# Double-width weight-part tiles and a Winograd seven-product feed-forward that carries its running sums in PSUM

A Trainium2 kernel in Tile, reviewed for correctness before it was run.

## The reference

~~~python
import jax
import jax.numpy as jnp
from jax import lax
import numpy as np
D_MODEL = 1024
BATCH = 1
SEQ = 512
DEPTH = 2
N_A_LAYERS = DEPTH // 2
N_B_LAYERS = DEPTH - N_A_LAYERS
HEAD_DIM = 64
MIX_WIDTH = D_MODEL
MEM_HEADS = 4
MEM_WIDTH = MEM_HEADS * HEAD_DIM
MAIN_WIDTH = MIX_WIDTH - MEM_WIDTH
CHUNK = 128
A_GROUPS = 6
A_GROUP_DIM = MAIN_WIDTH // A_GROUPS
FOX_HEADS = MAIN_WIDTH // HEAD_DIM
Q_BLOCK = 128
N_MEM = 256
D_FF = -(-8 * D_MODEL // (3 * 256)) * 256
RMS_EPS = 1e-6
LN_EPS = 1e-5
FORGET_BIAS = 4.0
kernel_name = "yoco_gmlp_fox_memory_hybrid"
def rmsnorm(x, g):
    xf = x.astype(jnp.float32)
    y = xf * lax.rsqrt(jnp.mean(xf * xf, axis=-1, keepdims=True) + RMS_EPS)
    return (y * g.astype(jnp.float32)).astype(x.dtype)
def layernorm(x, g, b):
    xf = x.astype(jnp.float32)
    mu = jnp.mean(xf, axis=-1, keepdims=True)
    xc = xf - mu
    y = xc * lax.rsqrt(jnp.mean(xc * xc, axis=-1, keepdims=True) + LN_EPS)
    return (y * g.astype(jnp.float32) + b.astype(jnp.float32)).astype(x.dtype)
def memory_attention(q_mem, mem_n, w_mem_kv):
    B, S, _ = q_mem.shape
    M = mem_n.shape[1]
    k, v = jnp.split(mem_n @ w_mem_kv, 2, axis=-1)
    q = q_mem.reshape(B, S, MEM_HEADS, HEAD_DIM)
    k = k.reshape(B, M, MEM_HEADS, HEAD_DIM)
    v = v.reshape(B, M, MEM_HEADS, HEAD_DIM)
    logits = jnp.einsum('bshd,bmhd->bhsm', q, k).astype(jnp.float32) * (HEAD_DIM ** -0.5)
    p = jax.nn.softmax(logits, axis=-1).astype(v.dtype)
    o = jnp.einsum('bhsm,bmhd->bshd', p, v)
    return o.reshape(B, S, MEM_WIDTH)
def chunked_spatial_gating(u, v, w_s, b_s, ln_g, ln_b):
    B, S, _ = u.shape
    u = jax.nn.gelu(u)
    v = layernorm(jax.nn.gelu(v), ln_g, ln_b)
    nc = S // CHUNK
    vc = v.reshape(B, nc, CHUNK, A_GROUPS, A_GROUP_DIM)
    mask = jnp.tril(jnp.ones((CHUNK, CHUNK), dtype=bool))
    w = jnp.where(mask[None], w_s, jnp.zeros((), w_s.dtype))
    s = jnp.einsum('gts,bcsgd->bctgd', w, vc) + b_s.T[None, None, :, :, None]
    return u * s.reshape(B, S, MAIN_WIDTH)
def forgetting_attention(q, k, v, log_f):
    B, S, H, Dh = q.shape
    c = jnp.cumsum(log_f, axis=1)
    cT = c.transpose(0, 2, 1)
    nb = S // Q_BLOCK
    qb = q.reshape(B, nb, Q_BLOCK, H, Dh).transpose(1, 0, 2, 3, 4)
    cb = cT.reshape(B, H, nb, Q_BLOCK).transpose(2, 0, 1, 3)
    kpos = jnp.arange(S)
    scale = Dh ** -0.5
    def block(args):
        i, qi, ci = args
        qpos = i * Q_BLOCK + jnp.arange(Q_BLOCK)
        logits = jnp.einsum('bthd,bshd->bhts', qi, k).astype(jnp.float32) * scale
        logits = logits + ci[..., :, None] - cT[..., None, :]
        mask = kpos[None, :] <= qpos[:, None]
        logits = jnp.where(mask, logits, -jnp.inf)
        p = jax.nn.softmax(logits, axis=-1).astype(v.dtype)
        return jnp.einsum('bhts,bshd->bthd', p, v)
    o = lax.map(block, (jnp.arange(nb), qb, cb))
    return o.transpose(1, 0, 2, 3, 4).reshape(B, S, H * Dh)
def setup_inputs(seed: int = 0) -> dict:
    key = jax.random.key(seed)
    ks = jax.random.split(key, 24)
    f32 = jnp.float32
    def dense(k, shape, fan_in):
        return jax.random.normal(k, shape, f32) * (fan_in ** -0.5)
    def gain(k, shape):
        return 1.0 + 0.05 * jax.random.normal(k, shape, f32)
    x = jax.random.normal(ks[0], (BATCH, SEQ, D_MODEL), f32)
    mem = jax.random.normal(ks[1], (BATCH, N_MEM, D_MODEL), f32)
    w_shared_kv = jnp.concatenate([
        dense(ks[19], (D_MODEL, 2 * MAIN_WIDTH), D_MODEL),
        0.1 * dense(ks[20], (D_MODEL, FOX_HEADS), D_MODEL)], axis=-1)
    return {
        'x': x,
        'mem': mem,
        'ln_mix_pre': gain(ks[2], (DEPTH, D_MODEL)),
        'ln_mix_post': gain(ks[3], (DEPTH, D_MODEL)),
        'ln_ffn_pre': gain(ks[4], (DEPTH, D_MODEL)),
        'ln_ffn_post': gain(ks[5], (DEPTH, D_MODEL)),
        'ln_mem': gain(ks[6], (DEPTH, D_MODEL)),
        'w_mem_kv': dense(ks[7], (DEPTH, D_MODEL, 2 * MEM_WIDTH), D_MODEL),
        'w_out': dense(ks[8], (DEPTH, MIX_WIDTH, D_MODEL), MIX_WIDTH),
        'w_ffn_gate': dense(ks[9], (DEPTH, D_MODEL, D_FF), D_MODEL),
        'w_ffn_up': dense(ks[10], (DEPTH, D_MODEL, D_FF), D_MODEL),
        'w_ffn_down': dense(ks[11], (DEPTH, D_FF, D_MODEL), D_FF),
        'w_in_a': dense(ks[12], (N_A_LAYERS, D_MODEL, 2 * MAIN_WIDTH + MEM_WIDTH), D_MODEL),
        'w_spatial': dense(ks[13], (N_A_LAYERS, A_GROUPS, CHUNK, CHUNK), CHUNK),
        'b_spatial': 1.0 + 0.05 * jax.random.normal(ks[14], (N_A_LAYERS, A_GROUPS, CHUNK), f32),
        'ln_v_g': gain(ks[15], (N_A_LAYERS, MAIN_WIDTH)),
        'ln_v_b': 0.02 * jax.random.normal(ks[16], (N_A_LAYERS, MAIN_WIDTH), f32),
        'ln_shared': gain(ks[17], (D_MODEL,)),
        'w_shared_kv': w_shared_kv,
        'b_forget': FORGET_BIAS + 0.1 * jax.random.normal(ks[18], (FOX_HEADS,), f32),
        'w_in_b': dense(ks[21], (N_B_LAYERS, D_MODEL, MAIN_WIDTH + MEM_WIDTH), D_MODEL),
    }
def reference(x, mem, ln_mix_pre, ln_mix_post, ln_ffn_pre, ln_ffn_post, ln_mem,
              w_mem_kv, w_out, w_ffn_gate, w_ffn_up, w_ffn_down, w_in_a,
              w_spatial, b_spatial, ln_v_g, ln_v_b, ln_shared, w_shared_kv,
              b_forget, w_in_b):
    B, S, _ = x.shape
    h = x
    k_s = v_s = log_f_s = None
    for layer in range(DEPTH):
        a = rmsnorm(h, ln_mix_pre[layer])
        mem_n = rmsnorm(mem, ln_mem[layer])
        if layer < N_A_LAYERS:
            proj = a @ w_in_a[layer]
            u = proj[..., :MAIN_WIDTH]
            v = proj[..., MAIN_WIDTH:2 * MAIN_WIDTH]
            q_mem = proj[..., 2 * MAIN_WIDTH:]
            main = chunked_spatial_gating(u, v, w_spatial[layer], b_spatial[layer],
                                          ln_v_g[layer], ln_v_b[layer])
        else:
            if layer == N_A_LAYERS:
                s_in = rmsnorm(h, ln_shared)
                kvf = s_in @ w_shared_kv
                k_s = kvf[..., :MAIN_WIDTH].reshape(B, S, FOX_HEADS, HEAD_DIM)
                v_s = kvf[..., MAIN_WIDTH:2 * MAIN_WIDTH].reshape(B, S, FOX_HEADS, HEAD_DIM)
                log_f_s = jax.nn.log_sigmoid(kvf[..., 2 * MAIN_WIDTH:].astype(jnp.float32)
                                             + b_forget.astype(jnp.float32))
            proj = a @ w_in_b[layer - N_A_LAYERS]
            q = proj[..., :MAIN_WIDTH].reshape(B, S, FOX_HEADS, HEAD_DIM)
            q_mem = proj[..., MAIN_WIDTH:]
            main = forgetting_attention(q, k_s, v_s, log_f_s)
        mixed = jnp.concatenate([main, memory_attention(q_mem, mem_n, w_mem_kv[layer])], axis=-1)
        h = h + rmsnorm(mixed @ w_out[layer], ln_mix_post[layer])
        f = rmsnorm(h, ln_ffn_pre[layer])
        f = (jax.nn.silu(f @ w_ffn_gate[layer]) * (f @ w_ffn_up[layer])) @ w_ffn_down[layer]
        h = h + rmsnorm(f, ln_ffn_post[layer])
    return h
_drawn_inputs = setup_inputs
def setup_inputs(seed=0):
    import zlib
    import numpy as np
    out = dict(_drawn_inputs(seed))
    spreads = {}
    factors = {'ln_mem': 5.18,
     'ln_v_b': 5.969,
     'b_forget': 28.472,
     'b_spatial': 2.788,
     'ln_v_g': 4.021,
     'ln_shared': 8.0}
    for name, (base, spread) in spreads.items():
        noise = np.random.default_rng([zlib.crc32(name.encode()), seed]).standard_normal(out[name].shape)
        drawn = base * np.exp(spread * noise) if base else spread * noise
        out[name] = jnp.asarray(drawn.astype(out[name].dtype))
    for name, factor in factors.items():
        out[name] = (out[name] * factor).astype(out[name].dtype)
    return out
~~~

## The kernel before

This version passed the check below.

Parts that the change does not touch are left out, as marked.

~~~python
from contextlib import ExitStack
import concourse.bass as bass
import concourse.tile as tile
from concourse import mybir
from concourse._compat import with_exitstack
F32 = mybir.dt.float32
F32R = mybir.dt.float32r
BF16 = mybir.dt.bfloat16
AF = mybir.ActivationFunctionType
ALU = mybir.AluOpType
AX = mybir.AxisListType
PSUM = bass.MemoryType.PSUM
P = 128
T = 512
D = 1024
KT = 8
TB = T // P
NMEM = 256
MAIN = 768
NG = 6
HID = 22
HEADS = 12
MH = 4
RMS_EPS = 1e-6
LN_EPS = 1e-5
NEG = -1.0e30
G_MIX_PRE, G_MIX_POST, G_FFN_PRE, G_FFN_POST, G_MEM, G_SHARED = 0, 2, 4, 6, 8, 10
HALVES = ((0, 256), (256, 512))
FULL = (0, 512)
ORDER = (6, 7, 0, 1, 2, 3, 4, 5)
@with_exitstack
def hybrid(ctx: ExitStack, tc: tile.TileContext, i: dict, out: bass.AP):
    nc = tc.nc
    cp = ctx.enter_context(tc.tile_pool(name="const", bufs=1))
    ap = ctx.enter_context(tc.tile_pool(name="acts", bufs=36))
    yp = ctx.enter_context(tc.tile_pool(name="plain", bufs=12))
    tp = ctx.enter_context(tc.tile_pool(name="temps", bufs=4))
    wp = ctx.enter_context(tc.tile_pool(name="weights", bufs=4))
    sp = ctx.enter_context(tc.tile_pool(name="small", bufs=8))
    pp = ctx.enter_context(tc.tile_pool(name="psum", bufs=3, space=PSUM))
# ... lines 41 to 45 left out
    def act(s, dt=F32R, shape=(P, T)):
        return ap.tile(list(shape), dt, tag="a", name=name(s))
    def plain(s, shape=(P, T), dt=F32):
        return yp.tile(list(shape), dt, tag="y", name=name(s))
    def prob(s, shape=(P, T)):
        return tp.tile(list(shape), F32, tag="p", name=name(s), bufs=6)
    def temp(s, shape=(P, T), tag="t", bufs=4, dt=F32):
        return tp.tile(list(shape), dt, tag=tag, name=name(s), bufs=bufs)
    def small(s, n=4, dt=F32):
        return sp.tile([P, n], dt, tag=f"s{n}", name=name(s))
    def ps(tag, shape=(P, T), s="ps"):
        return pp.tile(list(shape), F32, tag=tag, name=name(s), bufs=2 if tag == "tr" else 3)
    V, A, PE, G = nc.vector, nc.scalar, nc.tensor, nc.gpsimd
# ... lines 59 to 62 left out
    def idle(n, t, behind=None):
        def run():
            o = ps("tr", s="idle")
            for _ in range(n):
                PE.matmul(o, t[:, :P], t, start=True, stop=True)
        if behind is None:
            return run()
        with tc.issue_after(behind.ins):
            run()
    zero = zeros()
    idle(10, zero)
    gains = cp.tile([P, 11 * 8 + 8], F32, name="gains")
# ... lines 75 to 78 left out
    ident = cp.tile([P, P], F32, name="ident")
    tmp = temp("ones")
    V.memset(tmp, 1.0)
    G.affine_select(out=ident, in_=tmp[:, :P], pattern=[[1, P]], compare_op=ALU.is_equal,
                    fill=0.0, base=0, channel_multiplier=-1)
    tri = cp.tile([P, T], F32R, name="tri")
    G.affine_select(out=tri, in_=tmp, pattern=[[1, T]], compare_op=ALU.is_ge,
                    fill=0.0, base=0, channel_multiplier=-1)
    ident_b = cp.tile([P, P], BF16, name="ident_b")
    V.tensor_copy(ident_b, ident)
    neg_f = temp("neg_f")
    V.memset(neg_f, 0.0)
    G.affine_select(out=neg_f[:, :P], in_=neg_f[:, :P], pattern=[[-1, P]], compare_op=ALU.is_ge,
                    fill=NEG, base=0, channel_multiplier=1)
    neg = cp.tile([P, P], BF16, name="neg")
    V.tensor_copy(neg, neg_f[:, :P])
    avg = cp.tile([P, 1], F32, name="avg")
    V.memset(avg, 1.0 / D)
    mhalf = cp.tile([P, 4], F32, name="mhalf")
    V.memset(mhalf, -0.5)
    rms_eps = cp.tile([P, 1], F32, name="rms_eps")
    V.memset(rms_eps, RMS_EPS)
    early = cp.tile([P, 1], F32, name="early")
    A.activation(early, avg, AF.Copy, scale=2.0)
    def pair_of_parts(n=512, aside=False):
        if aside:
            return act("whi"), act("wlo")
        return (wp.tile([P, 512], F32R, tag="hi", name=name("whi"), bufs=8)[:, :n],
                wp.tile([P, 512], F32R, tag="lo", name=name("wlo"), bufs=8)[:, :n])
    def cut(pair, w):
        return [(pair[0][:, d : d + w], pair[1][:, d : d + w]) for d in range(0, pair[0].shape[1], w)]
    def loaded(src):
        raw = wp.tile([P, 1024], F32, tag="raw", name=name("raw"), bufs=4)
        last_load[0] = nc.sync.dma_start(raw, src)
        return raw
    def prepared(src, shape, eng=None):
        raw = wp.tile([P, 1024], F32, tag="raw", name=name("raw"), bufs=4)
        n = shape[0] * shape[1]
        dst = raw[:, :n].rearrange("p (a b) -> p a b", a=src.shape[1]) if len(src.shape) == 3 else raw[:, :n]
        last_load[0] = nc.sync.dma_start(dst, src)
        return weight_parts(raw, shape, eng)
    def weight_parts(raw, shape, eng=None):
        n = shape[0] * shape[1]
        parts = []
        for d in range(0, n, 512):
            pair = pair_of_parts(min(512, n - d))
            split(raw[:, d : min(d + 512, n)], *pair, eng)
            parts += cut(pair, shape[1])
        return parts
    def moving_pair(src, aside=False):
        raw = wp.tile([P, 1024], F32, tag="raw", name=name("raw"), bufs=4)
        last_load[0] = nc.sync.dma_start(raw.rearrange("p (m c) -> p m c", m=4), src)
        four = raw.rearrange("p (m k c) -> p m k c", m=4, k=2)
        parts = []
        for x in range(2):
            hi, lo = (t.rearrange("p (m c) -> p m c", m=4) for t in pair_of_parts(aside=aside))
            split(four[:, :, x, :], hi, lo)
            parts.append((hi, lo))
        return parts
    def out_weights(layer, kp, dh, aside=False):
        return moving_pair(i["w_out"][layer, 4 * dh : 4 * dh + 4, :, 256 * kp : 256 * kp + 256]
                           .rearrange("m p c -> p m c"), aside)
    def down_weights(layer, k, dh, aside=False):
        return moving_pair(i["w_down"][layer, 4 * dh : 4 * dh + 4, :, k : k + 2, :]
                           .rearrange("m p k c -> p m (k c)"), aside)
    def token_products(o, x, w, tb, start, stop):
        c = slice(tb * P, (tb + 1) * P)
        return mm3(o.rearrange("p (m c) -> p m c", c=P), (x[0][:, c], x[1][:, c]), w, start, stop)
    def mm3(o, w, x, start, stop, more=False):
        PE.matmul(o, w[0], x[0], start=start, stop=False, skip_group_check=more)
        PE.matmul(o, w[0], x[1], start=False, stop=False, skip_group_check=more)
        return PE.matmul(o, w[1], x[0], start=False, stop=stop, skip_group_check=more)
    def group(ws, xs, cols, tags, nk=KT, what="ps", after={}, lag=0):
        c0, c1 = cols
        outs = [ps(t, (P, c1 - c0), s=what) for t in tags]
        def step(b, k):
            mm3(outs[b], ws[b][k], (xs[k][0][:, c0:c1], xs[k][1][:, c0:c1]), k == 0, k == nk - 1)
        last = len(ws) - 1
        for k in range(nk):
            for b in range(last):
                step(b, k)
            for x in range(0 if k == lag else k, k + 1) if k >= lag else ():
                step(last, x)
            if k in after:
                after[k]()
        return outs
    def queue(blocks):
        fs, loads = [], {}
        for load, some in blocks:
            loads.setdefault(max(len(fs) - 3, 0), []).append(load)
            fs += some
        def run(n):
            for f in (*loads.get(n, ()), fs[n]):
                f()
        return [lambda n=n: run(n) for n in range(len(fs))]
    def take(pieces, n):
        some = pieces[:n]
        del pieces[:n]
        return some
    def later(src_dst):
        with tc.issue_after(last_load[0].ins):
            for dst, src in src_dst:
                nc.sync.dma_start(dst, src)
    def split(src, hi, lo, eng=None):
        A.copy(hi, src)
        (eng or V).tensor_sub(lo, src, hi)
    def scaled_parts(src, g, hi, lo):
        A.activation(hi, src, AF.Copy, scale=g)
        V.scalar_tensor_tensor(out=lo, in0=src, scalar=g, in1=hi, op0=ALU.mult, op1=ALU.subtract)
# ... lines 188 to 193 left out
    class Norm:
        def __init__(self, width=T):
            self.r4 = small("r4")
            self.acc, self.width = None, width
# ... lines 198 to 205 left out
        def finish(self, cols):
# ... lines 207 to 216 left out
            rsqrt(self.r4[:, t0:t1], v[:, t0:t1], t1 - t0)
        def sums(self, tb, cols):
            return [self.acc[:, c + tb * P : c + (tb + 1) * P] for c in range(0, T, self.width)]
        def spread(self, cols, dst=None):
# ... lines 221 to 226 left out
    class PairNorm(Norm):
        def __init__(self):
            self.r4 = small("r4")
            self.sq = {}
        def pair(self, j, cols):
            c0, c1 = cols
            self.sq[j, cols] = prob("sq", (P, 2, 256))
            A.activation(self.sq[j, cols], h[:, 2 * j : 2 * j + 2, c0:c1], AF.Square)
            if j:
                V.tensor_add(self.sq[0, cols], self.sq[0, cols], self.sq[j, cols])
        def sums(self, tb, cols):
            c = slice(tb * P - cols[0], (tb + 1) * P - cols[0])
            return [self.sq[0, cols][:, x, c] for x in range(2)]
    h = cp.tile([P, KT, T], F32, name="h")
    rbc = cp.tile([P, T], F32, name="rbc")
    def normed_parts(block, k, cols, hi, lo):
        c0, c1 = cols
        scaled_parts(h[:, k, c0:c1], gain(block, k), hi[:, c0:c1], lo[:, c0:c1])
    def parts(s):
        return [(act(f"{s}hi"), act(f"{s}lo")) for _ in range(KT)]
    mem_kv = []
    rmem = cp.tile([P, NMEM], F32, name="rmem")
    r4m = cp.tile([P, 2], F32, name="r4m")
# ... lines 250 to 254 left out
    def mem_sums(memt):
# ... lines 256 to 258 left out
        return norm
    def rows(j):
        return slice(64 * j, 64 * j + 64), slice(64 - 64 * j, 128 - 64 * j)
    def stacked(f, cols, q, eng=None):
        c0, c1 = cols
        for j in range(2):
            own, other = rows(j)
            A.copy(q[j][own, c0:c1], f[own, c0:c1])
            (eng or V).tensor_sub(q[j][other, c0:c1], f[own, c0:c1], q[j][own, c0:c1])
    def mem_key_weights(layer):
        return [prepared(i["w_mem_k"][layer, m], (KT, P)) for m in range(2)]
    def mem_inputs(layer, memt):
        xs = []
        for k in range(KT):
# ... lines 273 to 275 left out
        return xs
    def mem_project(layer, xs, wk):
        keys = []
        wv = [prepared(i["w_mem_v"][layer, kh], (4, 256)) for kh in range(2)]
# ... lines 280 to 321 left out
    class Softmax:
        def __init__(self):
            self.nmx, self.sm = small("nmx"), small("sm")
            self.p, self.tr = {}, {}
        def weigh(self, tb, lg, p):
            c = slice(tb, tb + 1)
            V.reduce_max(out=self.nmx[:, c], in_=lg, axis=AX.X, negate=True)
# ... lines 329 to 344 left out
    class MemHead(Softmax):
        def __init__(self, layer, pr, j, q, dst):
            super().__init__()
            self.kv, self.pr, self.j, self.q, self.dst = mem_kv[layer], pr, j, q[pr], dst
# ... lines 349 to 368 left out
    class FoxHead(Softmax):
        TURNS = ((0,), (1, 3), (2,))
        def __init__(self, pr, j, vals, dst):
            super().__init__()
            self.pr, self.j, self.vals, self.dst = pr, j, vals, dst
# ... lines 374 to 390 left out
        def values(self, b):
            if b == 0:
                self.o = ps("mm", s="o")
            at = 0
            for sb in self.TURNS[b]:
                n = T - sb * P
                v = self.vals[:, sb, self.j, :, :].rearrange("p a b -> p (a b)")
                for x, part in enumerate(self.tr[b]):
                    PE.matmul(self.o[:, sb * P :], v, part[:, at : at + n],
                              start=(sb, x) == (0, 0), stop=(sb, x) == (2, 1))
# ... lines 401 to 403 left out
    def attend(heads, before={}, between={}):
        steps = ("T0", "S3", "F0", "T1", "S2", "N3", "F1", "V0", "S1", "N2", "T2", "F2", "S0", "N1", "V1", "N0",
                 "F3", "V2", "F4")
        r, late = None, []
        for n, u in enumerate(list(heads) + [None]):
            more = list(between.get(n, ()))
            due = [len(more) * (x + 1) // 5 for x in range(5)]
            ahead = list(before.get(n, ()))
            done = 0
            for what in steps:
                x = int(what[1])
                if what[0] == "F":
                    for f in late + ahead[:1] + more[done : due[x]]:
                        f()
                    late, ahead = [], ahead[1:]
                    done = due[x]
                elif what[0] in "SN":
                    if u:
                        (u.logits if what[0] == "S" else u.norm)(x)
                elif r and x in r.blocks:
                    rest = (r.transpose if what[0] == "T" else r.values)(x)
                    if rest:
                        late.append(rest)
            assert not ahead
            r = u
        for f in late:
            f()
    def mem_heads(layer, q, mixed):
        heads = [MemHead(layer, pr, j, q, mixed) for pr in range(2) for j in range(2)]
        return heads
    def layer_a():
        a = parts("a")
        pre = Norm()
        wq, raws = ([], []), [wp.tile([P, 1024], F32, tag="raw", name=name("raw"), bufs=4) for _ in range(2)]
        def query_weights(m, c0, c1):
            last_load[0] = nc.sync.dma_start(raws[m][:, c0:c1], i["w_a_q"][m][:, c0:c1])
            for c in range(c0, c1, 512):
                pair = pair_of_parts()
                split(raws[m][:, c : c + 512], *pair)
                wq[m].extend(cut(pair, P))
        def tokens(k0, k1):
            nc.sync.dma_start(h[:, k0:k1, :], i["x"][:, k0:k1, :])
            for k in range(k0, k1):
                normed_parts(G_MIX_PRE, k, FULL, *a[k])
        query_weights(0, 0, 512)
        tokens(0, 1)
        query_weights(1, 0, 1024)
        tokens(1, 2)
        tokens(2, 4)
        query_weights(0, 512, 1024)
# ... lines 454 to 456 left out
        def value_block(j):
# ... lines 458 to 461 left out
            def piece(tk, kh):
                if kh == 0:
                    o.append(ps("mm", (P, 256), s="v"))
                c = slice(tk * P, (tk + 1) * P)
                for k in range(4 * kh, 4 * kh + 4):
                    mm3(o[tk], (a[k][0][:, c], a[k][1][:, c]), w[k], k == 0, k == KT - 1)
                if kh:
                    if tk % 2 == 0:
                        vg[j, tk // 2] = plain("vg", (P, 2, 256))
                    A.activation(vg[j, tk // 2][:, tk % 2, :], o[tk], AF.Copy, scale=pre.r4[:, tk : tk + 1])
            return load, [lambda tk=tk, kh=kh: piece(tk, kh) for tk in range(TB) for kh in range(2)]
        with tc.tile_pool(name="sgu", bufs=1) as lp:
            bsp = lp.tile([P, NG, P], F32, name="bsp")
            fill = queue([value_block(j) for j in range(3)])
            outs = [ps(t) for t in ("mm", "lg")]
            for k in range(KT):
                for o, w in zip(outs, wq):
                    end = mm3(o, w[k], a[k], k == 0, k == KT - 1)
                    if k == 0:
                        idle(2, zero, end)
            for f in take(fill, 1):
                f()
            for k in range(KT):
                pre.add(h[:, k, :])
            for cols in HALVES:
                pre.finish(cols)
            memt = load_mem()
# ... lines 489 to 516 left out
            vrows = lp.tile([2 * NG, P], F32, name="vrows")
            vcols = lp.tile([P, 2 * NG], F32, name="vcols")
# ... lines 519 to 521 left out
            wsf = wp.tile([P, 1024], F32, tag="raw", name="wsf", bufs=4)
# ... lines 523 to 527 left out
            mv = lp.tile([P, TB, 2], F32, name="mv")
# ... lines 529 to 537 left out
            def stats():
                for tk in range(TB):
                    st = sp.tile([P, 3, 6], F32, tag="bn", name=name("bn"))
# ... lines 541 to 600 left out
        return mix_tail(0, mixed, ys)
    def tail_of(xs, load, ys, eps=None, last=False):
        ws = {}
        nk = len(xs)
# ... lines 605 to 649 left out
    def residual(o, k, cols, post):
        c0, c1 = cols
        V.scalar_tensor_tensor(out=h[:, k, c0:c1], in0=o, scalar=gain(post, k), in1=h[:, k, c0:c1],
                               op0=ALU.mult, op1=ALU.add)
    def out_part(layer, mixed):
        ys = [[None] * 2 for _ in range(TB)]
        def block(dh):
# ... lines 657 to 669 left out
        return ys, [block(dh) for dh in range(2)]
    def mix_tail(layer, mixed, ys):
        return tail_of([mixed[k] for k in ORDER[4:]], lambda kp, dh, aside: out_weights(layer, 2 + kp, dh, aside), ys)
    def boundary(phase, post, pre, nnorm, dst, block, evac, scaled=None):
# ... lines 674 to 676 left out
        def turn(half, pairs):
            cols = HALVES[half]
            c0, c1 = cols
            for j in pairs:
# ... lines 681 to 683 left out
                for x in range(2):
                    residual(tr[:, 256 * x : 256 * x + 256], 2 * j + x, cols, post)
                    if scaled is None:
                        normed_parts(pre, 2 * j + x, cols, *xs[2 * j + x])
                if scaled is not None:
                    scaled[j, half] = plain("hs", (P, 2, 256))
                    for x in range(2):
                        A.activation(scaled[j, half][:, x, :], h[:, 2 * j + x, c0:c1], AF.Copy,
                                     scale=gain(pre, 2 * j + x))
                    xs[j, half] = pair_parts("xs", scaled[j, half])
                nnorm.pair(j, cols)
        def inputs(half):
            if scaled is not None:
                return [tuple(t[:, k % 2, :] for t in xs[k // 2, half]) for k in range(KT)]
            c0, c1 = HALVES[half]
            return [tuple(t[:, c0:c1] for t in xs[k]) for k in range(KT)]
        for tb in range(3):
            tail(tb)
        turn(0, range(2))
        tail(3, lambda: turn(0, (2,)))
        turn(0, (3,))
        ws = [block(n) for n in range(4)]
        outs = group(ws, inputs(0), h0, ["mm", "lg"] * 2, lag=4,
                     after={3: lambda: turn(1, range(2)), 5: lambda: turn(1, range(2, 4))})
        nnorm.finish(h0)
        nnorm.spread(h0, dst)
        evac(outs, h0)
        outs = group(ws[:2], inputs(1), h0, ["mm", "lg"])
        nnorm.finish(h1)
        outs += group(ws[2:], inputs(1), h0, ["mm", "lg"])
        def close():
            nnorm.spread(h1, dst)
            evac(outs, h1)
        return xs, close
    def pair_parts(s, src, room=None):
        hi, lo = room or [act(f"{s}{n}", shape=(P, 2, 256)) for n in ("hi", "lo")]
        split(src, hi, lo)
        return hi, lo
    def combined(xs, scaled, xp):
        t3, d2, t4 = [], [], []
        for j in range(2):
            b11, b12, b21, b22 = (scaled[x] for x in ((j, 0), (j, 1), (j + 2, 0), (j + 2, 1)))
            V.tensor_sub(b11, b11, b12)
            V.tensor_sub(b12, b22, b12)
            t3.append(pair_parts("t3", b12))
            V.scalar_tensor_tensor(out=b22, in0=b11, scalar=-1.0, in1=b22, op0=ALU.mult, op1=ALU.subtract)
            d2.append(pair_parts("d2", b22))
            V.scalar_tensor_tensor(out=b21, in0=b22, scalar=-1.0, in1=b21, op0=ALU.mult, op1=ALU.subtract)
            t4.append(pair_parts("t4", b21, [xp.tile([P, 2, 256], F32R, tag="t4", name=name("t4")) for _ in range(2)]))
        def end():
            for j in range(2):
                split(scaled[j, 0], *xs[j, 1])
        halves = lambda pairs: [tuple(t[:, x, :] for t in p) for p in pairs for x in range(2)]
        quadrant = lambda j, half: halves([xs[j, half], xs[j + 1, half]])
        return (quadrant(0, 0), halves(t3), quadrant(2, 0), halves(d2), halves(t4), quadrant(2, 1), quadrant(0, 1)), end
    class Seven:
        def __init__(self, xs, src, tag, rows):
            self.xs, self.rows = xs, rows
            w1, w2 = loaded(src(0)), loaded(src(1))
            self.a = [w[:, d : d + 512] for w in (w1, w2) for d in (0, 512)]
            self.x, self.p = ps(tag, s="x"), ps(tag, (P, 256), s="a")
            self.q = ps(tag, (P, 256), s="e")
            self.s1, self.s2 = prob("s1"), prob("s2")
        def parts(self, src):
            pair = pair_of_parts()
            split(src, *pair)
            return pair
        def sums(self):
            a11, a12, a21, a22 = self.a
            self.s3 = temp("s3")
            V.tensor_add(self.s3, a11, a21)
            self.w1 = self.parts(a11)
            V.tensor_add(a21, a21, a22)
            self.w2 = self.parts(a12)
            V.tensor_add(a11, a21, a11)
            V.tensor_add(a12, a11, a12)
        def product(self, o, w, n, more=False):
            for k, w in enumerate(cut(w, P)):
                mm3(o, w, self.xs[n][k], k == 0 and not more, k == KT // 2 - 1, more)
        def run(self, what):
            a11, a12, a21, a22 = self.a
            left, right = (slice(*c) for c in HALVES)
            s1, s2 = self.s1, self.s2
            if what == 1:
                self.product(self.p, self.w1, 0)
                A.copy(s1[:, left], self.p)
            elif what == 2:
                self.product(self.x[:, left], self.w2, 2)
            elif what == 3:
                self.product(self.x[:, right], self.parts(a12), 5)
            elif what == 4:
                self.product(self.q, self.parts(a22), 4, True)
            elif what == 5:
                self.product(self.p, self.parts(a21), 6, True)
                A.copy(s1[:, right], self.p)
            elif what == 6:
                self.product(self.p, self.parts(a11), 3, True)
                A.copy(s2[:, left], self.p)
            else:
                self.product(self.q, self.parts(self.s3), 1)
                A.copy(s2[:, right], self.q)
        def end(self):
            left, right = (slice(*c) for c in HALVES)
            s1, s2 = self.s1, self.s2
            V.tensor_add(s2[:, left], self.q, s2[:, left])
            V.tensor_add(s2[:, right], self.p, s2[:, right])
            self.rows(1, s2)
            V.tensor_add(s1, self.x, s1)
            self.rows(0, s1)
    def sevens(pair, plain_first):
        if not plain_first:
            for make in pair:
                u = make()
                u.sums()
                for n in (1, 7, 2, 6, 4, 3, 5):
                    u.run(n)
                u.end()
            return
        us = []
        for make in pair:
            us.append(make())
            us[-1].sums()
            for n in (1, 2, 3):
                us[-1].run(n)
        for some in ((7, 6), (4, 5)):
            for u in us:
                for n in some:
                    u.run(n)
        for u in us:
            u.end()
    def feed_forward(layer, phase, xp, meanwhile=None):
        nnorm = PairNorm()
        rb = rbc
        groups = ((2, 8), (8, 14), (14, 18), (18, 22))
        def hidden(gate, up, f, cols):
            c0, c1 = cols
            n = c1 - c0
            gr = temp("gr")
            V.tensor_mul(gr[:, :n], gate, rb[:, c0:c1])
            s = temp("silu")
            A.activation(s[:, :n], gr[:, :n], AF.Silu)
            ff = temp("f")
            V.tensor_mul(ff[:, :n], up, s[:, :n])
            split(ff[:, :n], f[0][:, c0:c1], f[1][:, c0:c1])
        gates = [None, None]
        def gate_rows(row, g):
            V.tensor_mul(g, g, rb)
            A.activation(g, g, AF.Silu, scale=-1.0 if row else 1.0)
            gates[row] = g
        def up_rows(row, u, fs):
            if row:
                V.scalar_tensor_tensor(out=u, in0=u, scalar=-1.0, in1=gates[1], op0=ALU.mult, op1=ALU.mult)
            else:
                V.tensor_mul(u, u, gates[0])
            split(u, *fs[len(fs) - 2 + row])
        fs = [(act("fhi"), act("flo")) for _ in range(2)]
        def first(n):
            return prepared(i["w_up" if n % 2 else "w_gate"][layer, n // 2], (KT, P))
        def evac_first(outs, cols):
            for m in range(2):
                hidden(outs[2 * m], outs[2 * m + 1], fs[m], cols)
        scaled = {}
        a, close = boundary(phase, G_MIX_POST + layer, G_FFN_PRE + layer, nnorm, rb, first, evac_first, scaled)
        w = [down_weights(layer, 0, dh) for dh in range(2)]
        close()
        xs, last = combined(a, scaled, xp)
        last()
        ys = [[plain("y") for _ in range(2)] for _ in range(TB)]
        for tb in range(TB):
            for dh in range(2):
                o = ps("lg" if dh else "mm", s="y")
                for k in range(2):
                    token_products(o, fs[k], w[dh][k], tb, k == 0, k == 1)
                A.copy(ys[tb][dh], o)
        for gi, (k0, k1) in enumerate(groups):
            fs = []
            for m in range(k0, k1, 2):
                if meanwhile and m == k1 - 2 and gi == len(groups) - 1:
                    next(meanwhile)
                fs += [(act("fhi"), act("flo")) for _ in range(2)]
                sevens((lambda: Seven(xs, lambda n: i["w_gate"][layer, m + n], "mm", gate_rows),
                        lambda: Seven(xs, lambda n: i["w_up"][layer, m + n], "lg",
                                      lambda row, t: up_rows(row, t, fs))), m == 2)
            nk = k1 - k0
            if gi == len(groups) - 1:
                if meanwhile:
                    next(meanwhile)
                eps = small("eps")
                V.tensor_mul(eps, nnorm.r4, nnorm.r4)
                V.reciprocal(eps, eps)
                V.tensor_scalar_mul(eps, eps, RMS_EPS)
                return tail_of(fs, lambda kp, dh, aside, k0=k0: down_weights(layer, k0 + 2 * kp, dh, aside), ys, eps,
                               layer == 1)
            for dh in range(2):
                outs = [ps("mm" if tb < 2 else "lg", s="y") for tb in range(TB)]
                for kp in range(nk // 2):
                    w = down_weights(layer, k0 + 2 * kp, dh)
                    for x in range(2):
                        k = 2 * kp + x
                        for tb in range(TB):
                            token_products(outs[tb], fs[k], w[x], tb, k == 0, k == nk - 1)
                for tb in range(TB):
                    V.tensor_add(ys[tb][dh], outs[tb], ys[tb][dh])
    def layer_b(phase, fp):
        bnorm = PairNorm()
        r4b = bnorm.r4
        qm = [(act("q"), act("q")) for _ in range(2)]
        qs = [plain("q") for _ in range(6)]
        def queries(m, o, cols):
            c0, c1 = cols
            f = qs[m] if m < 6 else temp("q")
            V.scalar_tensor_tensor(out=f[:, c0:c1], in0=o, scalar=0.125, in1=rbc[:, c0:c1],
                                   op0=ALU.mult, op1=ALU.mult)
            if m >= 6:
                stacked(f, cols, qm[m - 6])
        first = (6, 7, 0, 1)
        def evac_first(outs, cols):
            for m, o in zip(first, outs):
                queries(m, o, cols)
        a, close = boundary(phase, G_FFN_POST, G_MIX_PRE + 1, bnorm, rbc,
                            lambda n: prepared(i["w_b_q"][first[n]], (KT, P)), evac_first)
        for m in range(2, 6):
            [o] = group([prepared(i["w_b_q"][m], (KT, P))], a, FULL, ["mm" if m % 2 else "lg"])
            if m == 2:
                close()
            queries(m, o, FULL)
        mixed = [None] * KT
        split_vals = [fp.tile([P, TB, 2, 2, 64], F32R, name=f"vals{n}") for n in range(2)]
# ... lines 912 to 946 left out
        wf = wp.tile([P, KT, HEADS], F32, tag="wf", name="wf", bufs=1)
        wfs = wp.tile([P, KT, 2, HEADS], F32R, tag="wfs", name="wfs", bufs=1)
# ... lines 949 to 961 left out
        bf = cp.tile([P, HEADS], F32, name="bf")
        later([(bf, i["b_f"].partition_broadcast(P))])
        def fsmall(s, dt=F32):
            return sp.tile([P, TB, HEADS], dt, tag="fs", name=name(s), bufs=10)
# ... lines 966 to 968 left out
        for tb in range(TB):
            V.scalar_tensor_tensor(out=z[:, tb, :], in0=zs[:, tb, :], scalar=r4b[:, tb : tb + 1], in1=bf,
                                   op0=ALU.mult, op1=ALU.add)
        az, e, w1, l1, c1_ = fsmall("az"), fsmall("e"), fsmall("w1"), fsmall("l1"), fsmall("c1")
        A.activation(az, z, AF.Abs)
        A.activation(e, az, AF.Exp, scale=-1.0)
        V.tensor_scalar_add(w1, e, 1.0)
        A.activation(l1, w1, AF.Ln)
        V.scalar_tensor_tensor(out=c1_, in0=w1, scalar=-1.0, in1=e, op0=ALU.add, op1=ALU.subtract)
        V.reciprocal(w1, w1)
        V.tensor_mul(c1_, c1_, w1)
        V.tensor_sub(l1, l1, c1_)
        lf = fsmall("lf")
        V.scalar_tensor_tensor(out=lf, in0=z, scalar=0.0, in1=l1, op0=ALU.min, op1=ALU.subtract)
        lfh, lfl = fsmall("lfh", F32R), fsmall("lfl", F32R)
        split(lf, lfh, lfl)
        for f in take(fill, 6):
            f()
        cs = ps("mm", s="cs")
        for tb in range(TB):
            n = T - tb * P
            for part in (lfh, lfl):
                PE.matmul(cs[:HEADS, tb * P :], part[:, tb, :], tri[:, :n],
                          start=(tb == 0 and part is lfh), stop=(tb == TB - 1 and part is lfl))
        cc = tp.tile([P, T], F32R, tag="acc", name="cc", bufs=2)
        ch, cl, nh, nl = (cc[32 * n : 32 * n + HEADS, :] for n in range(4))
        A.copy(ch, cs[:HEADS, :])
        V.tensor_sub(cl, cs[:HEADS, :], ch)
        A.activation(nh, ch, AF.Copy, scale=-1.0)
        V.tensor_sub(nl, ch, cs[:HEADS, :])
        qcs, kcs = [[act(s) for _ in range(2)] for s in ("qc", "kc")]
        for t in qcs + kcs:
            G.memset(t[64:68, :].bitcast(F32), 1.0)
        pair = {}
        def pair_split(pr):
            pair["q"], pair["k"] = pair_of_parts(), pair_of_parts()
            split(qs[pr], *pair["q"])
            split(keys[pr], *pair["k"])
        def head_parts(u, n):
            own, other = rows(u.j)
            qc, kc = qcs[n % 2], kcs[n % 2]
            u.parts = qa, qc, ka, kc = act("qa"), qc, act("ka"), kc
            (qh, ql), (kh, kl) = pair["q"], pair["k"]
            for dst, src in ((qa[own, :], qh), (qa[other, :], ql), (ka[own, :], kh), (ka[other, :], kh),
                             (qc[:64, :], qh), (kc[:64, :], kl)):
                nc.sync.dma_start(dst.bitcast(F32), src[own, :].bitcast(F32))
            nc.sync.dma_start(qc[66:68, :].bitcast(F32), cc[n : n + 33 : 32, :].bitcast(F32))
            nc.sync.dma_start(kc[64:66, :].bitcast(F32), cc[64 + n : 64 + n + 33 : 32, :].bitcast(F32))
        heads, before = mem_heads(1, qm, mixed), {}
        for n in range(HEADS):
            pr, j = divmod(n, 2)
            u = FoxHead(pr, j, split_vals[pr % 2], mixed)
            def values(u=u):
                for t2 in range(2):
                    src = vals[u.pr // 2, t2][:, :, (u.pr % 2) * P : (u.pr % 2 + 1) * P]
                    dst = u.vals[:, 2 * t2 : 2 * t2 + 2]
                    split(src.rearrange("p a (b c) -> p a b c", b=2), dst[:, :, :, 0, :], dst[:, :, :, 1, :])
            make = lambda u=u, n=n: head_parts(u, n)
            before[len(heads) - 1] = [make] if j else [lambda pr=pr: pair_split(pr), make, values]
            heads.append(u)
        ys, outs = out_part(1, mixed)
        more = queue(outs)
        between = {n: take(fill, c) for n, c in enumerate((3, 3, 4, 4, 4, 4, 4, 4, 3, 3, 3, 3))}
        for n, c in zip(range(12, 17), (2, 3, 3, 4, 4)):
            between[n] = take(more, c)
        assert not fill and not more
        attend(heads, before, between)
        return mix_tail(1, mixed, ys)
    phase = layer_a()
    def memory():
        xs = mem_inputs(1, load_mem())
        yield
        mem_kv.append(mem_project(1, xs, mem_key_weights(1)))
        yield
    with tc.tile_pool(name="ffn0", bufs=4) as xp:
        phase = feed_forward(0, phase, xp, memory())
    with tc.tile_pool(name="fox", bufs=1) as fp:
        phase = layer_b(phase, fp)
    with tc.tile_pool(name="ffn1", bufs=4) as xp:
# ... lines 1048 to 1071 left out
def kernel(**inputs):
# ... lines 1073 to 1108 left out
    aps = {n[3:]: nc.dram_tensor(n, a.shape, mybir.dt.from_np(a.dtype), kind="ExternalInput").ap()
           for n, a in arrays.items()}
    out = nc.dram_tensor("out", (P, KT, T), F32, kind="ExternalOutput").ap()
# ... lines 1112 to 1117 left out
~~~

## The change

The hi/lo weight parts move from eight 512-wide slots per tag to four 1024-wide slots, so a loaded weight tile is split into one pair and sliced. The gate and up projections keep the seven-product Winograd scheme with its signs rearranged, so the shared partial sums chain in PSUM: the P1 bank is copied to seed `c`, and `c` is copied to seed `b`. Later products accumulate on those copies, which removes some of the separate SBUF additions and the final `end` step. The first pair of each layer still issues products 1 and 2 early for both matrices, because their inputs are ready first.

~~~diff
--- before.py
+++ after.py
@@ -99,13 +99,11 @@
     rms_eps = cp.tile([P, 1], F32, name="rms_eps")
     V.memset(rms_eps, RMS_EPS)
     early = cp.tile([P, 1], F32, name="early")
     A.activation(early, avg, AF.Copy, scale=2.0)
-    def pair_of_parts(n=512, aside=False):
-        if aside:
-            return act("whi"), act("wlo")
-        return (wp.tile([P, 512], F32R, tag="hi", name=name("whi"), bufs=8)[:, :n],
-                wp.tile([P, 512], F32R, tag="lo", name=name("wlo"), bufs=8)[:, :n])
+    def pair_of_parts(n=1024):
+        return (wp.tile([P, 1024], F32R, tag="hi", name=name("whi"), bufs=4)[:, :n],
+                wp.tile([P, 1024], F32R, tag="lo", name=name("wlo"), bufs=4)[:, :n])
     def cut(pair, w):
         return [(pair[0][:, d : d + w], pair[1][:, d : d + w]) for d in range(0, pair[0].shape[1], w)]
     def loaded(src):
         raw = wp.tile([P, 1024], F32, tag="raw", name=name("raw"), bufs=4)
@@ -118,22 +116,25 @@
         last_load[0] = nc.sync.dma_start(dst, src)
         return weight_parts(raw, shape, eng)
     def weight_parts(raw, shape, eng=None):
         n = shape[0] * shape[1]
-        parts = []
+        hi, lo = pair_of_parts(n)
         for d in range(0, n, 512):
-            pair = pair_of_parts(min(512, n - d))
-            split(raw[:, d : min(d + 512, n)], *pair, eng)
-            parts += cut(pair, shape[1])
-        return parts
+            c = slice(d, min(d + 512, n))
+            split(raw[:, c], hi[:, c], lo[:, c], eng)
+        return cut((hi, lo), shape[1])
     def moving_pair(src, aside=False):
         raw = wp.tile([P, 1024], F32, tag="raw", name=name("raw"), bufs=4)
         last_load[0] = nc.sync.dma_start(raw.rearrange("p (m c) -> p m c", m=4), src)
-        four = raw.rearrange("p (m k c) -> p m k c", m=4, k=2)
+        four = lambda t: t.rearrange("p (m k c) -> p m k c", m=4, k=2)
+        if not aside:
+            pair = pair_of_parts()
+            split(raw, *pair)
+            return [tuple(four(t)[:, :, x, :] for t in pair) for x in range(2)]
         parts = []
         for x in range(2):
-            hi, lo = (t.rearrange("p (m c) -> p m c", m=4) for t in pair_of_parts(aside=aside))
-            split(four[:, :, x, :], hi, lo)
+            hi, lo = (act(s).rearrange("p (m c) -> p m c", m=4) for s in ("whi", "wlo"))
+            split(four(raw)[:, :, x, :], hi, lo)
             parts.append((hi, lo))
         return parts
     def out_weights(layer, kp, dh, aside=False):
         return moving_pair(i["w_out"][layer, 4 * dh : 4 * dh + 4, :, 256 * kp : 256 * kp + 256]
@@ -434,12 +435,13 @@
     def layer_a():
         a = parts("a")
         pre = Norm()
         wq, raws = ([], []), [wp.tile([P, 1024], F32, tag="raw", name=name("raw"), bufs=4) for _ in range(2)]
+        whole = [pair_of_parts() for _ in range(2)]
         def query_weights(m, c0, c1):
             last_load[0] = nc.sync.dma_start(raws[m][:, c0:c1], i["w_a_q"][m][:, c0:c1])
             for c in range(c0, c1, 512):
-                pair = pair_of_parts()
+                pair = tuple(t[:, c : c + 512] for t in whole[m])
                 split(raws[m][:, c : c + 512], *pair)
                 wq[m].extend(cut(pair, P))
         def tokens(k0, k1):
             nc.sync.dma_start(h[:, k0:k1, :], i["x"][:, k0:k1, :])
@@ -722,96 +724,85 @@
     def combined(xs, scaled, xp):
         t3, d2, t4 = [], [], []
         for j in range(2):
             b11, b12, b21, b22 = (scaled[x] for x in ((j, 0), (j, 1), (j + 2, 0), (j + 2, 1)))
-            V.tensor_sub(b11, b11, b12)
-            V.tensor_sub(b12, b22, b12)
+            V.tensor_sub(b11, b12, b11)
+            V.tensor_add(b12, b22, b12)
             t3.append(pair_parts("t3", b12))
-            V.scalar_tensor_tensor(out=b22, in0=b11, scalar=-1.0, in1=b22, op0=ALU.mult, op1=ALU.subtract)
+            V.scalar_tensor_tensor(out=b22, in0=b22, scalar=-1.0, in1=b11, op0=ALU.mult, op1=ALU.subtract)
             d2.append(pair_parts("d2", b22))
-            V.scalar_tensor_tensor(out=b21, in0=b22, scalar=-1.0, in1=b21, op0=ALU.mult, op1=ALU.subtract)
+            V.tensor_add(b21, b22, b21)
             t4.append(pair_parts("t4", b21, [xp.tile([P, 2, 256], F32R, tag="t4", name=name("t4")) for _ in range(2)]))
         def end():
             for j in range(2):
                 split(scaled[j, 0], *xs[j, 1])
         halves = lambda pairs: [tuple(t[:, x, :] for t in p) for p in pairs for x in range(2)]
         quadrant = lambda j, half: halves([xs[j, half], xs[j + 1, half]])
         return (quadrant(0, 0), halves(t3), quadrant(2, 0), halves(d2), halves(t4), quadrant(2, 1), quadrant(0, 1)), end
     class Seven:
-        def __init__(self, xs, src, tag, rows):
-            self.xs, self.rows = xs, rows
-            w1, w2 = loaded(src(0)), loaded(src(1))
-            self.a = [w[:, d : d + 512] for w in (w1, w2) for d in (0, 512)]
-            self.x, self.p = ps(tag, s="x"), ps(tag, (P, 256), s="a")
-            self.q = ps(tag, (P, 256), s="e")
-            self.s1, self.s2 = prob("s1"), prob("s2")
+        def __init__(self, xs, src, tags, rows):
+            self.xs, self.tags, self.rows = xs, tags, rows
+            self.w1, self.w2 = loaded(src(0)), loaded(src(1))
+            self.s2 = prob("s2")
         def parts(self, src):
-            pair = pair_of_parts()
+            pair = pair_of_parts(src.shape[1])
             split(src, *pair)
-            return pair
+            return [cut(tuple(t[:, d : d + 512] for t in pair), P) for d in range(0, src.shape[1], 512)]
         def sums(self):
-            a11, a12, a21, a22 = self.a
-            self.s3 = temp("s3")
-            V.tensor_add(self.s3, a11, a21)
-            self.w1 = self.parts(a11)
-            V.tensor_add(a21, a21, a22)
-            self.w2 = self.parts(a12)
-            V.tensor_add(a11, a21, a11)
+            (a11, a12), (a21, a22) = ([w[:, d : d + 512] for d in (0, 512)] for w in (self.w1, self.w2))
+            w = self.w = {}
+            w[1], w[2] = self.parts(self.w1)
+            V.tensor_sub(a11, a21, a11)
+            [w[7]] = self.parts(a11)
+            V.tensor_sub(a21, a21, a22)
+            V.tensor_sub(a11, a11, a22)
             V.tensor_add(a12, a11, a12)
-        def product(self, o, w, n, more=False):
-            for k, w in enumerate(cut(w, P)):
-                mm3(o, w, self.xs[n][k], k == 0 and not more, k == KT // 2 - 1, more)
+            w[6], w[3] = self.parts(self.w1)
+            w[5], w[4] = self.parts(self.w2)
+        def product(self, o, n, x, start=False):
+            for k, w in enumerate(self.w[n]):
+                mm3(o, w, self.xs[x][k], k == 0 and start, k == KT // 2 - 1, True)
+        def bank(self, n, s):
+            return ps(self.tags[n], (P, 256), s=s)
         def run(self, what):
-            a11, a12, a21, a22 = self.a
             left, right = (slice(*c) for c in HALVES)
-            s1, s2 = self.s1, self.s2
             if what == 1:
-                self.product(self.p, self.w1, 0)
-                A.copy(s1[:, left], self.p)
+                self.a = self.bank(0, "a")
+                self.product(self.a, 1, 0, True)
+                self.c = self.bank(0, "c")
+                A.copy(self.c, self.a)
+            elif what == 7:
+                self.e = self.bank(1, "e")
+                self.product(self.e, 7, 1, True)
+                self.es = temp("es", (P, 256))
+                A.copy(self.es, self.e)
+            elif what == 6:
+                self.product(self.c, 6, 3)
+                self.b = self.bank(1, "b")
+                A.copy(self.b, self.c)
             elif what == 2:
-                self.product(self.x[:, left], self.w2, 2)
-            elif what == 3:
-                self.product(self.x[:, right], self.parts(a12), 5)
+                self.product(self.a, 2, 2)
+            elif what == 5:
+                self.product(self.b, 5, 6)
+                A.copy(self.s2[:, right], self.b)
             elif what == 4:
-                self.product(self.q, self.parts(a22), 4, True)
-            elif what == 5:
-                self.product(self.p, self.parts(a21), 6, True)
-                A.copy(s1[:, right], self.p)
-            elif what == 6:
-                self.product(self.p, self.parts(a11), 3, True)
-                A.copy(s2[:, left], self.p)
+                self.product(self.c, 4, 4)
+                V.tensor_add(self.s2[:, right], self.s2[:, right], self.es)
+                V.tensor_add(self.s2[:, left], self.c, self.es)
+                self.rows(1, self.s2)
             else:
-                self.product(self.q, self.parts(self.s3), 1)
-                A.copy(s2[:, right], self.q)
-        def end(self):
-            left, right = (slice(*c) for c in HALVES)
-            s1, s2 = self.s1, self.s2
-            V.tensor_add(s2[:, left], self.q, s2[:, left])
-            V.tensor_add(s2[:, right], self.p, s2[:, right])
-            self.rows(1, s2)
-            V.tensor_add(s1, self.x, s1)
-            self.rows(0, s1)
+                self.product(self.b, 3, 5)
+                self.rows(0, (self.a, self.b))
     def sevens(pair, plain_first):
-        if not plain_first:
-            for make in pair:
-                u = make()
-                u.sums()
-                for n in (1, 7, 2, 6, 4, 3, 5):
-                    u.run(n)
-                u.end()
-            return
         us = []
         for make in pair:
             us.append(make())
             us[-1].sums()
-            for n in (1, 2, 3):
+            for n in (1, 2) if plain_first else (1, 7, 6, 2, 5, 4, 3):
                 us[-1].run(n)
-        for some in ((7, 6), (4, 5)):
-            for u in us:
-                for n in some:
-                    u.run(n)
-        for u in us:
-            u.end()
+        for u in us if plain_first else ():
+            for n in (7, 6, 4, 5, 3):
+                u.run(n)
     def feed_forward(layer, phase, xp, meanwhile=None):
         nnorm = PairNorm()
         rb = rbc
         groups = ((2, 8), (8, 14), (14, 18), (18, 22))
@@ -825,18 +816,21 @@
             ff = temp("f")
             V.tensor_mul(ff[:, :n], up, s[:, :n])
             split(ff[:, :n], f[0][:, c0:c1], f[1][:, c0:c1])
         gates = [None, None]
-        def gate_rows(row, g):
-            V.tensor_mul(g, g, rb)
-            A.activation(g, g, AF.Silu, scale=-1.0 if row else 1.0)
-            gates[row] = g
-        def up_rows(row, u, fs):
+        def scaled_row(row, src, by):
             if row:
-                V.scalar_tensor_tensor(out=u, in0=u, scalar=-1.0, in1=gates[1], op0=ALU.mult, op1=ALU.mult)
-            else:
-                V.tensor_mul(u, u, gates[0])
-            split(u, *fs[len(fs) - 2 + row])
+                V.tensor_mul(src, src, by)
+                return src
+            t = prob("s1")
+            for o, c in zip(src, HALVES):
+                V.tensor_mul(t[:, slice(*c)], o, by[:, slice(*c)])
+            return t
+        def gate_rows(row, src):
+            gates[row] = scaled_row(row, src, rb)
+            A.activation(gates[row], gates[row], AF.Silu)
+        def up_rows(row, src, fs):
+            split(scaled_row(row, src, gates[row]), *fs[len(fs) - 2 + row])
         fs = [(act("fhi"), act("flo")) for _ in range(2)]
         def first(n):
             return prepared(i["w_up" if n % 2 else "w_gate"][layer, n // 2], (KT, P))
         def evac_first(outs, cols):
@@ -860,10 +854,10 @@
             for m in range(k0, k1, 2):
                 if meanwhile and m == k1 - 2 and gi == len(groups) - 1:
                     next(meanwhile)
                 fs += [(act("fhi"), act("flo")) for _ in range(2)]
-                sevens((lambda: Seven(xs, lambda n: i["w_gate"][layer, m + n], "mm", gate_rows),
-                        lambda: Seven(xs, lambda n: i["w_up"][layer, m + n], "lg",
+                sevens((lambda: Seven(xs, lambda n: i["w_gate"][layer, m + n], ("mm", "lg"), gate_rows),
+                        lambda: Seven(xs, lambda n: i["w_up"][layer, m + n], ("lg", "mm"),
                                       lambda row, t: up_rows(row, t, fs))), m == 2)
             nk = k1 - k0
             if gi == len(groups) - 1:
                 if meanwhile:
@@ -1000,9 +994,10 @@
         for t in qcs + kcs:
             G.memset(t[64:68, :].bitcast(F32), 1.0)
         pair = {}
         def pair_split(pr):
-            pair["q"], pair["k"] = pair_of_parts(), pair_of_parts()
+            both = pair_of_parts()
+            pair["q"], pair["k"] = (tuple(t[:, d : d + 512] for t in both) for d in (0, 512))
             split(qs[pr], *pair["q"])
             split(keys[pr], *pair["k"])
         def head_parts(u, n):
             own, other = rows(u.j)
~~~

## The check

The check is the build for the chip, then a run in the instruction-level simulator with its race detector on. The run must end, and the outputs must be finite and agree with the reference within bounds. The ways it can end:

A. it passes
B. a data race: two accesses to the same memory (SBUF, PSUM or DRAM) that nothing orders, a PSUM bank conflict among them
C. a semaphore race: a wait that different increments can meet, or an increment or clear that is not ordered with a wait and can change what the wait sees
D. deadlock or hang: instructions wait on each other for ever, whether the build finds the cycle, the simulator stops, or the run times out
E. NaN or inf turns up in an output or on the way
F. wrong values: finite, but they differ from the reference by more than the check allows
G. a read of memory that was never written or still holds another tile's data, or an access out of bounds
H. the build refuses the kernel: no space, an operand or instruction that the hardware rules do not allow, or a check of the builder such as low-precision accumulation
I. the chip stops the program with an error

## The review, before the run

**Algebra.** `a` holds P1 and becomes P1+P2, which is C11. `c` is P1+P6, which is U2. `b` is a copy of U2 plus P5, and P3 then makes it C12. `s2[:, right]` must be U2+P5+P7, and `s2[:, left]` is U2+P4+P7. The right half therefore needs run(5) to write it before run(4) adds `es`.

**Order of the runs (least trust).** Run 5 holds the only fresh write, `A.copy(self.s2[:, right], self.b)`. Run 4 does `V.tensor_add(self.s2[:, right], self.s2[:, right], self.es)` and then `self.rows(1, self.s2)`.

- The normal order `(1, 7, 6, 2, 5, 4, 3)` puts 5 before 4 and is right.
- The plain-first order is `(1, 2)` and then `for n in (7, 6, 4, 5, 3)`, which puts 4 before 5.
- `feed_forward` passes `m == 2`, and the first group is `(2, 8)`. Both layers therefore take this path on their first pair, for gate and for up.

There the add reads 256 columns of a fresh `prob("s2")` tile that nothing has written. `__init__` only allocates the tile, and runs 1, 2, 7 and 6 never touch `s2`.

Tile cannot repair this. It orders the later `A.copy` behind the earlier read, following the code as written. Tag "p" has six slots, and `PairNorm.pair` alone creates eight tiles in it during the preceding boundary. The bytes therefore most likely still belong to an earlier tile, and the simulator refuses that read. If it did not, row 1 of the gate would be garbage. The old order `(4, 5)` was harmless, because there the two products wrote separate destinations and were joined in `end`.

**PSUM seeds.** `A.copy(self.c, self.a)` and `A.copy(self.b, self.c)` seed banks that are then accumulated with start=False. The Trainium skill's PSUM page says that ScalarE writes leave the written-bits alone, so an earlier matmul must have set columns 0–255. The users just before the first pair are 256-wide `group` outputs and 512-wide `ys` products, which set them. Some users are left out of view, so a small risk of wrong values remains, but it would show later than the `s2` read.

**PSUM slots.** "mm" and "lg" have three banks each.
- Plain-first: gate `a`, `c` take two mm banks, up `a`, `c` take two lg banks, and gate `e` takes the third lg bank.
- Gate `b` reuses the bank of `e` once `A.copy(self.es, self.e)` is done.
- Up `e` takes the third mm bank, and up `b` follows. No cycle.

**Weight slots.** Each Seven takes four pairs of "hi" and "lo", and there are four slots.
- Up's w1/w2 pair waits for gate products 1 and 2.
- Up's w7 pair can take the slot of gate's w7 pair once gate product 7 is done, and that product reads only gate's own pair. No cycle.
- `boundary` holds four full pairs, as many bytes as before.

**SBUF space.** 4×1024 against 8×512 per tag is unchanged.

**In-place weight sums.** `V.tensor_sub(a11, a21, a11)` follows the split of `w1`, and `w[7]` is split before `a11` changes again. Tile tracks both orders.

**Shapes.** `parts` returns two lists for 1024 columns and one for 512, matching the unpacking. The strided `[P, 4, 128]` view from `moving_pair` matches the output view. `query_weights` and `pair_split` slice the wide pair correctly.

**Engine operands.** Each vector operation has at most one PSUM input, and PSUM writes are fp32.

**Semaphores and races.** Tile generates all of them, and no access escapes its tracking.

Chances: A 2%, B 1%, C 0%, D 2%, E 4%, F 4%, G 84%, H 3%, I 0%.
Forecast: G.

## The result

The version read memory that it had not written, or went out of bounds.

~~~text
RuntimeError: Attempt to read data for sbuf tensor s2_1_2440 (id: 379) accessed memory that's potentially conflicting with
  - sq_22_1954 (line 51, id: 304)
~~~

## The repair

A later version passed the same check. Against the failing version:

~~~diff
--- before.py
+++ after.py
@@ -794,19 +794,19 @@
                 self.rows(0, (self.a, self.b))
     def sevens(pair, plain_first):
         us = []
         for make in pair:
             us.append(make())
             us[-1].sums()
             for n in (1, 2) if plain_first else (1, 7, 6, 2, 5, 4, 3):
                 us[-1].run(n)
         for u in us if plain_first else ():
-            for n in (7, 6, 4, 5, 3):
+            for n in (7, 6, 5, 4, 3):
                 u.run(n)
     def feed_forward(layer, phase, xp, meanwhile=None):
         nnorm = PairNorm()
         rb = rbc
         groups = ((2, 8), (8, 14), (14, 18), (18, 22))
         def hidden(gate, up, f, cols):
             c0, c1 = cols
             n = c1 - c0
             gr = temp("gr")
~~~

## Why

The fault is the order in which the plain-first path of `sevens` issues its products.

**Who writes `s2`.** In the new `Seven`, `__init__` only allocates it with `self.s2 = prob("s2")`. Runs 1, 7, 6 and 2 never touch it. Run 5 writes the right half with `A.copy(self.s2[:, right], self.b)`. Run 4 then expects that half to hold U2 + P5, because its first vector operation adds to it in place: `V.tensor_add(self.s2[:, right], self.s2[:, right], self.es)`. Run 5 must therefore come before run 4.

**The two orders.** The ordinary path uses `(1, 7, 6, 2, 5, 4, 3)`, with 5 before 4. The plain-first path issues `(1, 2)` for both matrices and then `for n in (7, 6, 4, 5, 3)` for each. It is chosen by `m == 2`. The first group is `(2, 8)`, so this is the first pair of each call of `feed_forward`, for gate and up alike.

**How the message arises.** On that path the `tensor_add` in run 4 is the first instruction that touches `s2`, and it reads the tile as well as writing it. Tile gives a tile its slot at its first write, which is this same instruction, so the read finds whatever the slot held before.

Tag "p" has `bufs=6`. In the boundary just before, `PairNorm.pair` makes one `sq` tile for each of four `j` in each of two halves, so eight tiles pass through six slots. The message agrees: the read is of `s2_1_2440`, and the conflicting bytes are those of `sq_22_1954`. Both come from `prob`.

**Worse than one stale read.** Had the read gone through, run 4 would have called `self.rows(1, self.s2)` with a wrong right half. For the gate, `gates[1]` is `s2` itself, multiplied by `rb` and passed through Silu in place. Run 5 would then have overwritten its right half with bare U2 + P5. For up, the split into `fs` would already have happened. This follows from the code; not run.

**Why the old version was safe.** It also issued 4 before 5 here. There run 4 accumulated into `self.q` and run 5 into `self.p`, and run 5 copied `self.p` to `s1[:, right]`. `end` joined the sums later, so neither run needed the other's result. The rewrite moved the join into run 4 and gave `s2[:, right]` its first write in run 5, but kept run 4 before run 5 on this path.

**The repair.** It is one line: `for n in (7, 6, 4, 5, 3)` becomes `for n in (7, 6, 5, 4, 3)`. Run 5 now writes the right half, run 4 adds `es` to it and writes the left half, and `rows(1, ...)` runs on a complete tile that nothing overwrites afterwards. Run 3 still follows run 5, so `b` gathers P5 before P3.

This is a cure. The missing value is now computed before it is used, whereas a memset of `s2` would have removed the cause of this message and left wrong sums.

**What had nothing to do with it.** Nothing else changed and the repaired version passed. The double-width weight pairs, the sign changes in `combined`, the PSUM seeds by `A.copy` and the ordinary order therefore needed no repair to pass this check.

**Not settled.** The message does not say whether the gate's or the up's `s2` was caught. Code order puts the gate's run 4 first. The naming helper is left out above, so the numbers in the names do not decide it.

## On a chip

Yes: by the code, the add would take stale bytes from the reused slot into row 1 of the first gate and up pair, and run 5 would then overwrite half of the gate's finished row, so the hidden activations would be wrong. Nothing shown says that the chip would report such a read; only the simulator's refusal is shown.

## The review in hindsight

The review named the cause, the lines and the letter. The deciding step was to ask for each run which half of `s2` it writes and which it reads, giving "The right half therefore needs run(5) to write it before run(4) adds `es`", and then to check that against both orders. Counting eight `sq` tiles through six slots of tag "p" predicted the kind of tile that the message names.

One flaw is real. "If it did not, row 1 of the gate would be garbage" stops early. Since `gates[1]` is `s2` itself, the late `A.copy` in run 5 would also have destroyed the right half after the Silu, so the order would give wrong values even over a zeroed tile. That shows that a memset would not have been a repair.

The doubt over the PSUM seeds was left open with a small risk, and the passing repair shows no failure there.

## What to carry to other kernels

When a rewrite moves a final join into one of the steps, steps that could be issued in either order may no longer be, so list for each step what it reads and writes and test every sequence in the code against that list, the special first-trip path included. An in-place add as the first instruction to touch a pooled tile reads whatever the slot held before. Where the missing term is computed later in the code, prefer mending the order to clearing the tile, since a clear removes the complaint without supplying the term.
